# A change to a kernel

A Trainium2 kernel in raw Bass. Each change is traced through the code before it is run; then its result is given, and at the end why.

## The inputs

From the reference program:

~~~python
D_MODEL = 1024
BATCH = 1
SEQ = 1024
DEPTH = 2
DEC_BATCH = 8
DEC_SEQ = 8
PAST_LEN = 4096
PAGE_SIZE = 128
HEAD_DIM = 64
A_HEADS = 8
A_KV_HEADS = 2
A_GROUP = A_HEADS // A_KV_HEADS
A_WINDOW = 128
A_Q = A_HEADS * HEAD_DIM
A_KV = A_KV_HEADS * HEAD_DIM
B_WIDTH = D_MODEL // 2
CONV_WIDTH = 3
C_WIDTH = D_MODEL // 2
POOL_WINDOWS = (2, 4, 8, 16)
C_GROUPS = len(POOL_WINDOWS)
C_GROUP_WIDTH = C_WIDTH // C_GROUPS
POOL_MAX = max(POOL_WINDOWS)
D_HEADS = 8
D_QKV = D_HEADS * HEAD_DIM
D_BRANCHES = ((128, 1), (512, 4), (2048, 16))
D_WINDOW_MAX = max(w for w, _ in D_BRANCHES)
EVEN_IN = A_Q + 2 * A_KV + 3 * B_WIDTH
EVEN_MIX = A_Q + B_WIDTH
ODD_IN = C_WIDTH + 3 * D_QKV
ODD_MIX = C_WIDTH + D_QKV
D_MLP = 4 * D_MODEL
N_EVEN = (DEPTH + 1) // 2
N_ODD = DEPTH // 2
DEEPNORM_ALPHA = (2 * DEPTH) ** 0.25
DEEPNORM_BETA = (8 * DEPTH) ** -0.25
LN_EPS = 1e-5
kernel_name = "hybrid_swa_conv_pool_dilated_step"
~~~

The reference program's inputs, by name, type and shape:

~~~text
x_prompt: float32 [1, 1024, 1024]
x_sample: float32 [8, 8, 1024]
cache_a_k: float32 [1, 8, 128, 2, 64]
cache_a_v: float32 [1, 8, 128, 2, 64]
state_b_conv: float32 [1, 8, 2, 512]
state_c_pool: float32 [1, 8, 15, 512]
cache_d_k: float32 [1, 8, 2048, 8, 64]
cache_d_v: float32 [1, 8, 2048, 8, 64]
even_w_in: float32 [1, 1024, 2304]
even_b_in: float32 [1, 2304]
a_sinks: float32 [1, 8]
b_conv_w: float32 [1, 3, 512]
even_w_out: float32 [1, 1024, 1024]
even_b_out: float32 [1, 1024]
odd_w_in: float32 [1, 1024, 2048]
odd_b_in: float32 [1, 2048]
c_w_group: float32 [1, 4, 128, 128]
c_scale: float32 [1, 512]
odd_w_out: float32 [1, 1024, 1024]
odd_b_out: float32 [1, 1024]
mlp_w1: float32 [2, 1024, 4096]
mlp_w2: float32 [2, 4096, 1024]
ln1_g: float32 [2, 1024]
ln1_b: float32 [2, 1024]
ln2_g: float32 [2, 1024]
ln2_b: float32 [2, 1024]
~~~

## The kernel

This version passes the check below. Parts that the changes do not touch are left out, as marked.

~~~python
import numpy as np
import concourse.bass as bass
from concourse import mybir
from contextlib import ExitStack
P = 128
D_MODEL, SEQ, DEC_BATCH, DEC_SEQ = 1024, 1024, 8, 8
NS = DEC_BATCH * DEC_SEQ
NT = SEQ + NS
KC = D_MODEL // P
HD = 64
A_HEADS, A_WINDOW = 8, 128
B_WIDTH, CONV_W = 512, 3
D_HEADS = 8
D_BRANCHES = ((128, 1), (512, 4), (2048, 16))
D_WINDOW = 2048
POOL_WINDOWS = (2, 4, 8, 16)
POOL_HIST = 15
ALPHA = float(4 ** 0.25)
EPS = 1e-5
QSCALE = HD ** -0.5
NEG = -1.0e30
N_HB = 8
GROUP = ((0, 384), (384, 384), (768, 320))
TILE_COLS = P
N_TILES = 9
EVEN_IN, EVEN_OUT, MLP_TILES, ODD_IN, ODD_OUT = 18, 8, 64, 16, 8
T_EIN = 0
T_EOUT = T_EIN + EVEN_IN
T_MLP = (T_EOUT + EVEN_OUT, T_EOUT + EVEN_OUT + MLP_TILES + ODD_IN + ODD_OUT)
T_OIN = T_MLP[0] + MLP_TILES
T_OOUT = T_OIN + ODD_IN
W_TILES = T_MLP[1] + MLP_TILES
NSLOT = 4
NRAW = 2
C_EBIN = 0
C_CONV = C_EBIN + EVEN_IN
C_EBOUT = C_CONV + CONV_W * 4
C_OBIN = C_EBOUT + KC
C_CSCALE = C_OBIN + ODD_IN
C_OBOUT = C_CSCALE + 4
C_LNG = C_OBOUT + KC
C_LNB = C_LNG + 4 * KC
N_COLS = C_LNB + 4 * KC
U_EIN = 0
U_EOUT = U_EIN + 3 * EVEN_IN
U_MLP = (U_EOUT + 3 * EVEN_OUT, U_EOUT + 3 * EVEN_OUT + N_HB * 24 + 3 * ODD_IN + 12 + 3 * ODD_OUT)
U_OIN = U_MLP[0] + N_HB * 24
U_OOUT = U_OIN + 3 * ODD_IN + 12
H_UNITS = 12 * N_HB
BACK_CHUNKS = ((0, 1, 2), (3, 4, 5), (6, 7))
FRONT_AT = {8 * (g + 1) + 2 * tt: (g, tt) for g in range(3) for tt in range(3)}
SCALE_AT = {v + 2: gt for v, gt in FRONT_AT.items()}
BACK_AT = {8 * (g + 1) + 7 + p: (g, (2 * p, 2 * p + 1)) for g in range(3) for p in range(4)}
XS_IN, XS_MIX0, XS_LN0, XS_LN1, XS_MIX1, XS_LN2 = 0, 3, 6, 30, 54, 57
XS_LN = (XS_LN0, XS_LN1, XS_LN2)
NB_D = 10
KEYS_D = NB_D * P + NS
COPY_PARTS = 12
PAIRS_D = 4
STEPS_D = 8 * PAIRS_D
PER_SEQ = STEPS_D // DEC_BATCH
QB_ORDER = (7, 0, 6, 1, 5, 2, 4, 3)
N_JOBS_A = 17
def build(nc, io):
    F32, F32R = mybir.dt.float32, mybir.dt.float32r
    ALU, ACT, AX = mybir.AluOpType, mybir.ActivationFunctionType, mybir.AxisListType
    ctx = ExitStack()
    with ctx:
        place = [nc.sbuf_base + (-nc.sbuf_base) % 64]
        def at(name, shape, dtype, offset):
            return nc.alloc_sbuf_tensor_at(name, shape, dtype, offset=offset)
# ... lines 72 to 80 left out
        R = KC * NT * 4
        o_xr, o_hr, o_xs = room(R), room(R), room(2 * R)
        o_ws, o_wr, o_scr = room(NSLOT * 8192), room(NRAW * 4096), room(18432)
        X = at("X", [P, KC, NT], F32, o_xr)
        XS = at("XS", [P, 2, KC, NT], F32R, o_xs)
        HID = at("HID", [P, 2, 4, NT], F32R, o_hr)
        Y = at("Y", [P, KC, NT], F32, o_hr)
        WS = at("WS", [P, NSLOT, 2, 1024], F32R, o_ws)
        WR = at("WR", [P, NRAW, 1024], F32, o_wr)
        ZN = at("ZN", [P, 3, 1024], F32, o_scr)
        ZE = at("ZE", [P, 3, 1024], F32, o_hr)
        RT = at("RT", [P, 2, 384], F32, o_scr + 12288)
        ST = at("ST", [P, 2, 384], F32, o_scr + 15360)
        q = o_xr
        KCT = at("KCT", [P, DEC_BATCH, P], F32, q)
        VCA = at("VCA", [P, DEC_BATCH, P], F32, q + 4096)
        BAS = at("BAS", [P, 4, 192], F32, q + 8192)
        QS = at("QS", [P, DEC_BATCH, 4, DEC_SEQ], F32, q + 11264)
        VNA = at("VNA", [P, P], F32, q + 12288)
        KTA = at("KTA", [P, NT], F32, q + 3 * 4 * NT)
        VA = at("VA", [P, 8, P], F32, q + 4 * 4 * NT)
        CB = at("CB", [P, 2 + SEQ], F32, q + 21504)
        CV = at("CV", [P, NT], F32, q + 25632)
        HT = at("HT", [P, NT], F32, q + 29984)
        SMA = at("SMA", [P, 4, 256], F32, o_scr)
        PTA = at("PTA", [P, 8, P], F32, o_scr + 4096)
        BA = at("BA", [P, 2, 4, 256], F32, o_scr + 10240)
        VT0 = at("VT0", [P, 2, 384], F32, o_scr)
        KTD = at("KTD", [P, 4, NT], F32, o_xr)
        VD = at("VD", [P, 8, 512], F32, o_xr + R // 2)
        PA = at("PA", [P, 16 + SEQ], F32, o_scr)
        PB = at("PB", [P, 16 + SEQ], F32, o_scr + 4160)
        PO = at("PO", [P, NT], F32, o_scr + 8320)
        SA = at("SA", [P, DEC_BATCH, 23], F32, o_scr + 12672)
        SB = at("SB", [P, DEC_BATCH, 23], F32, o_scr + 13408)
        VT1 = at("VT1", [P, 2, 384], F32, o_scr + 14144)
        TH = at("TH", [P, 2, 2, SEQ], F32, o_ws)
        SMB = at("SMB", [P, 2, 2, SEQ], F32, o_xs)
        SML = at("SML", [P, 2, 2, SEQ // 2], F32, o_xs + 16384)
# ... lines 120 to 122 left out
        VCD = at("VCD", [P, NB_D, 512], F32, o_xs + 45056)
        PTL = at("PTL", [P, 8, P], F32, o_xs + 65536)
        PTB = at("PTB", [P, 16, P], F32, o_wr)
        SMS = at("SMS", [P, KEYS_D], F32, o_scr)
        PTS = at("PTS", [P, NB_D + 1, P], F32, o_scr + 5376)
        BS = at("BS", [P, KEYS_D], F32, o_scr + 11008)
        BNEW = at("BNEW", [P, DEC_BATCH, NS], F32, o_scr + 16384)
        QBD = at("QBD", [P, 2, 4, 32], F32, o_xr + 33792)
        IDN = small("IDN", [P, P])
        COLS = small("COLS", [P, N_COLS])
        SINK = small("SINK", [P, 12])
        RC = small("RC", [P, 4, 16])
        CS = small("CS", [P, 4, DEC_BATCH, 2 + DEC_SEQ])
        BCO = small("BCO", [P, 4, 2])
        KN = small("KN", [NS, 512])
        VN = small("VN", [NS, 512])
        US = small("US", [P, 4, DEC_BATCH, POOL_HIST + DEC_SEQ])
        UO = small("UO", [P, 4, POOL_HIST])
        BNS = small("BNS", [P, 12])
        MV = small("MV", [P, 2, 2])
        NM = small("NM", [P, 2])
        EPSC = small("EPSC", [P, 1])
        SD = small("SD", [P, 2])
        RS = small("RS", [P, 2])
        NW = small("NW", [P, 2])
        NSINK = small("NSINK", [P, 12])
        MXS = small("MXS", [P, 3])
        MNA = small("MNA", [P, 2, 2])
        MND = small("MND", [P, 4, 2])
        SMU = small("SMU", [P, 4, 2])
        RDD = small("RDD", [P, 4, 2])
        SUS = small("SUS", [P, 1])
        RDS = small("RDS", [P, 1])
        MNS = small("MNS", [P, 4])
        DS = small("DS", [P, 4])
        ES = small("ES", [P, 4])
        SUM = small("SUM", [P, 4])
        RD = small("RD", [P, 4])
        o_gw = room(2048)
        GW = at("GW", [P, 4, P], F32, o_gw)
        OS = small("OS", [P, P])
        assert place[0] <= nc.sbuf_top, (place[0], nc.sbuf_top)
        PS = ctx.enter_context(nc.psum_tensor("PS", [P, 8, 512], F32))
        def bank(b, n=512):
            return PS[:, b, 0:n]
        def sem(name):
            return ctx.enter_context(nc.semaphore(name))
# ... lines 170 to 178 left out
        p_mm, p_evac = sem("p_mm"), sem("p_evac")
        h_mm, h_evac, h_sq, hid_hi, hid_ready = sem("h_mm"), sem("h_evac"), sem("h_sq"), sem("hid_hi"), sem("hid_ready")
        x_hi, x_split, res_ready = sem("x_hi"), sem("x_split"), sem("res_ready")
        ft_mm, mv_ready, std_ready, rs_ready, zn_ready = (sem("ft_mm"), sem("mv_ready"), sem("std_ready"),
                                                          sem("rs_ready"), sem("zn_ready"))
        bt_mm, b_evac, b_hi, b_evac_odd = sem("bt_mm"), sem("b_evac"), sem("b_hi"), sem("b_evac_odd")
        dve_link, vt_mm, vt_evac = sem("dve_link"), sem("vt_mm"), sem("vt_evac")
# ... lines 186 to 196 left out
        copied, stored_a, stored_d, stored_y = sem("copied"), sem("stored_a"), sem("stored_d"), sem("stored_y")
        stored_s = sem("stored_s")
        def back_bank(l, g, k):
            return (2, 3, 6, 7)[k % 4] if (l, g) == (3, 2) else 2 + k % 2
        def rows_out(l, g):
            return ZE if (l, g) == (3, 2) else ZN
        def high_by_vector(l, g):
            return l % 2 == 0 and g > 0
        def rows_in(l, t):
            b = 0 if t % 2 else 6 if t >= 6 and l % 2 == 0 else 4
            return PS[:, b:b + 2, :].rearrange("p a b -> p (a b)")
        def col(i, n=P):
            return COLS[0:n, i:i + 1]
        def tile_rows(t):
            return NS if t == N_TILES - 1 else P
        def job_a(n):
            pair, qb = divmod(n, 8)
            if n == N_JOBS_A - 1:
                return 0, 0, 192, 2, 0
            return (pair, qb, P, 1, 0) if qb == 0 else (pair, qb, 2 * P, 2, (qb - 1) * P)
# ... lines 217 to 231 left out
        PIECES_S = (4, 4, 2)
        KCS = (KC0, KC1, KC2)
# ... lines 234 to 257 left out
        def _(sp):
            def weight(t, first=0):
                if t >= NRAW:
                    sp.wait_ge(w_split, t - NRAW + 1)
                sp.dma_start(WR[:, t % NRAW, :], io["w"][t, :, :]).then_inc(w_in[t % NRAW], 16)
            def weight_loop(i, t0, j):
                t = 8 * i + (t0 + j)
                sp.wait_ge(w_split, t - NRAW + 1)
                sp.dma_start(WR[:, (t0 + j) % NRAW, :],
                             io["w"][bass.ds(t, 1), :, :].rearrange("a p n -> (a p) n")).then_inc(w_in[(t0 + j) % NRAW], 16)
# ... lines 268 to 383 left out
            for g, (c0, gw) in enumerate(GROUP):
                sp.wait_ge(b_evac, 72 + 8 * (g + 1) - (4 if g == 2 else 0))
                if g == 2:
                    sp.wait_ge(b_evac_odd, 4)
                sp.dma_start(io["y"][:, :, c0:c0 + gw], X[:, :, c0:c0 + gw]).then_inc(stored_y, 16)
            sp.wait_ge(stored_y, 48)
            sp.wait_ge(stored_a, 16 * 23)
            sp.wait_ge(stored_s, 16 * 21)
            sp.wait_ge(copied, 16 * (2 + 2 * N_HB * COPY_PARTS))
        @block.gpsimd
        def _(pool):
            def rest(slot, raw, hi):
                pool.wait_ge(w_hi, hi)
                pool.tensor_tensor(WS[:, slot, 1, :], WR[:, raw, :], WS[:, slot, 0, :].bitcast(F32),
                                   ALU.subtract).then_inc(w_split, 1)
            def one(t):
                rest(t % NSLOT, t % NRAW, t + 1)
            def ln_low(l, phase, quarter):
                if quarter < 3:
                    g = phase - 2
                    c0, gw = GROUP[g]
                    for k in BACK_CHUNKS[quarter]:
                        pool.wait_ge(b_hi, 24 * l + 8 * g + k + 1)
                        pool.tensor_tensor(XS[:, 1, k, c0:c0 + gw], X[:, k, c0:c0 + gw],
                                           XS[:, 0, k, c0:c0 + gw].bitcast(F32), ALU.subtract).then_inc(x_split, 1)
            def between(l, t0):
                for j in range(4):
                    one(t0 + j)
                    ln_low(l, 2, j)
                for phase in (3, 4):
                    for j in range(4):
                        ln_low(l, phase, j)
            def mlp(l):
                t0 = T_MLP[l]
                between(2 * l, t0)
                with pool.Fori(0, N_HB - 1) as i:
                    for j in range(8):
                        t = t0 + 4 + j
                        rest(t % NSLOT, t % NRAW, 8 * i + (t + 1))
                for j in range(4):
                    one(t0 + 60 + j)
            for t in range(T_MLP[0]):
                one(t)
            mlp(0)
            between(1, T_OIN)
            for t in range(T_OIN + 4, T_MLP[1]):
                one(t)
            mlp(1)
        @block.scalar
        def _(act):
# ... lines 434 to 436 left out
            def split_high(stage, src):
                for g, (c0, gw) in enumerate(GROUP):
                    if stage == 0:
                        act.wait_ge(x_in[g], 16)
                    if stage == 1:
                        act.wait_ge(p_evac, U_EOUT - 6 + 2 * (g + 1))
                    for k in (0, KC // 2):
                        if stage == 0 and g == 0 and k:
                            act.wait_ge(x_in0b, 16)
                        act.activation(XS[:, 0, k:k + KC // 2, c0:c0 + gw], src[:, k:k + KC // 2, c0:c0 + gw],
                                       ACT.Copy).then_inc(x_hi, 1)
# ... lines 448 to 456 left out
            def ln_weave(l, v):
                if v in BACK_AT:
                    g, chunks = BACK_AT[v]
                    c0, gw = GROUP[g]
                    chunks = [k for k in chunks if (l, g) != (3, 2) or k % 2 == 0]
                    for k in chunks:
                        act.wait_ge(bt_mm, 24 * l + 8 * g + k + 1)
                        act.activation(X[:, k, c0:c0 + gw], bank(back_bank(l, g, k), gw), ACT.Identity,
                                       scale=col(C_LNG + KC * l + k), bias=col(C_LNB + KC * l + k)).then_inc(b_evac, 1)
                    for k in chunks:
                        if l < 3 and not high_by_vector(l, g):
                            act.wait_ge(b_evac, 24 * l + 8 * g + k + 1)
                            act.activation(XS[:, 0, k, c0:c0 + gw], X[:, k, c0:c0 + gw], ACT.Copy).then_inc(b_hi, 1)
                if v in SCALE_AT:
                    g, tt = SCALE_AT[v]
                    n = 9 * l + 3 * g + tt
                    r = tile_rows(3 * g + tt)
                    act.wait_ge(rs_ready, n + 1)
                    if n >= 3:
                        act.wait_ge(bt_mm, 24 * l + 8 * g - (8 if (l, g) == (3, 2) else 0))
                    act.activation(rows_out(l, g)[0:r, tt, :], rows_in(l, 3 * g + tt)[0:r, :], ACT.Identity,
                                   scale=RS[0:r, n % 2:n % 2 + 1], bias=NM[0:r, n % 2:n % 2 + 1]).then_inc(zn_ready, 1)
                if v in FRONT_AT:
                    g, tt = FRONT_AT[v]
                    n = 9 * l + 3 * g + tt
                    r = tile_rows(3 * g + tt)
                    act.wait_ge(mv_ready, n + 1)
                    act.activation(SD[0:r, n % 2:n % 2 + 1], MV[0:r, n % 2, 1:2], ACT.Sqrt,
                                   bias=EPSC[0:r, :]).then_inc(std_ready, 1)
            def v_evac(n, g, dst, last):
                act.wait_ge(vt_mm, n + 1)
                b = PS[:, 4 + n % 2, 0:384].rearrange("p (t f) -> p t f", t=3)
                if g < 2:
                    act.activation(dst, b, ACT.Copy).then_inc(vt_evac, 1)
                else:
                    act.activation(dst, b[:, 0:2, :], ACT.Copy)
                    act.activation(last, b[0:NS, 2, :], ACT.Copy).then_inc(vt_evac, 1)
# ... lines 494 to 540 left out
            def hidden_super(l, i, weave, copy):
                for g, (c0, gw) in enumerate(GROUP):
                    for j in range(4):
                        u = 4 * g + j
                        n = 12 * i + (H_UNITS * l + u)
                        if weave is not None and g < 2:
                            ln_weave(weave, 24 + 2 * u)
                        act.wait_ge(h_mm, n + 1)
                        act.activation(RT[:, u % 2, 0:gw], bank(4 + u % 2, gw), ACT.Relu).then_inc(h_evac, 1)
                        act.wait_ge(h_evac, n + 1)
                        if not (isinstance(n, int) and n < 2):
                            act.wait_ge(hid_ready, n - 1)
                        act.activation(ST[:, u % 2, 0:gw], RT[:, u % 2, 0:gw], ACT.Square).then_inc(h_sq, 1)
                        act.wait_ge(h_sq, n + 1)
                        act.activation(HID[:, 0, j, c0:c0 + gw], ST[:, u % 2, 0:gw], ACT.Copy).then_inc(hid_hi, 1)
                        cache_copy(*copy, u)
                        if weave is not None and g < 2:
                            ln_weave(weave, 24 + 2 * u + 1)
# ... lines 559 to 575 left out
            def mlp(l, name, out):
                residual(l, 0)
                residual(l, 1)
                for v in range(24):
                    ln_weave(2 * l, v)
                hidden_super(l, 0, 2 * l, (name, out, N_HB - 1))
                with act.Fori(0, N_HB - 1) as i:
                    hidden_super(l, i + 1, None, (name, out, i))
                for v in range(24):
                    ln_weave(2 * l + 1, v)
# ... lines 586 to 670 left out
            for v in range(24, 40):
                ln_weave(3, v)
        @block.vector
        def _(dve):
            links = [0]
            def link(ins):
                links[0] += 1
                ins.then_inc(dve_link, 1)
                dve.wait_ge(dve_link, links[0])
# ... lines 680 to 691 left out
            def w_high(t):
                dve.wait_ge(w_in[t % NRAW], 16 * (t // NRAW + 1))
                dve.tensor_copy(WS[:, t % NSLOT, 0, :], WR[:, t % NRAW, :]).then_inc(w_hi, 1)
# ... lines 695 to 697 left out
            def ln_weave(l, v):
                if v in BACK_AT and high_by_vector(l, BACK_AT[v][0]):
                    g, chunks = BACK_AT[v]
                    c0, gw = GROUP[g]
                    for k in chunks:
                        dve.wait_ge(b_evac, 24 * l + 8 * g + k + 1)
                        dve.tensor_copy(XS[:, 0, k, c0:c0 + gw], X[:, k, c0:c0 + gw]).then_inc(b_hi, 1)
                if v in FRONT_AT:
                    g, tt = FRONT_AT[v]
                    n = 9 * l + 3 * g + tt
                    r, e = tile_rows(3 * g + tt), slice(n % 2, n % 2 + 1)
                    FT = rows_in(l, 3 * g + tt)
                    if n >= 2:
                        dve.wait_ge(zn_ready, n - 1)
                    dve.wait_ge(ft_mm, n + 1)
                    dve.bn_stats(BNS[0:r, 0:6], FT[0:r, 0:512])
                    link(dve.bn_stats(BNS[0:r, 6:12], FT[0:r, 512:1024]))
                    dve.bn_aggr(MV[0:r, n % 2, :], BNS[0:r, :]).then_inc(mv_ready, 1)
                    dve.wait_ge(std_ready, n + 1)
                    link(dve.reciprocal(RS[0:r, e], SD[0:r, e]))
                    link(dve.scalar_tensor_tensor(out=NW[0:r, e], in0=MV[0:r, n % 2, 1:2], scalar=EPS, in1=RS[0:r, e],
                                                  op0=ALU.add, op1=ALU.mult))
                    link(dve.scalar_tensor_tensor(out=NW[0:r, e], in0=NW[0:r, e], scalar=-0.5, in1=RS[0:r, e],
                                                  op0=ALU.mult, op1=ALU.mult))
                    link(dve.scalar_tensor_tensor(out=RS[0:r, e], in0=NW[0:r, e], scalar=1.5, in1=RS[0:r, e],
                                                  op0=ALU.add, op1=ALU.mult))
                    dve.scalar_tensor_tensor(out=NM[0:r, e], in0=MV[0:r, n % 2, 0:1], scalar=-1.0, in1=RS[0:r, e],
                                             op0=ALU.mult, op1=ALU.mult).then_inc(rs_ready, 1)
            def taken(u):
                return bank(6 + u % 2)
            w_high(0)
# ... lines 729 to 880 left out
            def down_super(l, i, weave, first=False):
                for g, (c0, gw) in enumerate(GROUP):
                    for m in range(8):
                        v = 8 * g + m
                        dve.wait_ge(p_mm, 24 * i + (U_MLP[l] + v + 1))
                        if first:
                            dve.scalar_tensor_tensor(out=X[:, m, c0:c0 + gw], in0=X[:, m, c0:c0 + gw], scalar=ALPHA,
                                                     in1=taken(v)[:, 0:gw], op0=ALU.mult, op1=ALU.add).then_inc(p_evac, 1)
                        else:
                            dve.tensor_tensor(X[:, m, c0:c0 + gw], X[:, m, c0:c0 + gw], taken(v)[:, 0:gw],
                                              ALU.add).then_inc(p_evac, 1)
                        if g == 2 and m % 2 == 1:
                            if weave is None:
                                w_high_loop(i, T_MLP[l] + m // 2 + 2 * NSLOT)
                            elif l == 0:
                                w_high(T_OIN + m // 2)
                        if weave is not None:
                            ln_weave(weave, v)
            def mlp(l):
                hidden_low(l, 0, 2 * l)
                dve.wait_ge(x_split, XS_LN[2 * l] + 24)
                down_super(l, 0, None, True)
                hidden_low(l, 1, None)
                with dve.Fori(1, N_HB - 1) as i:
                    down_super(l, i, None)
                    hidden_low(l, i + 1, None)
                down_super(l, N_HB - 1, 2 * l + 1)
# ... lines 908 to 1056 left out
            for v in range(24, 40):
                ln_weave(3, v)
            c0, gw = GROUP[2]
            for k in range(1, KC, 2):
                dve.wait_ge(bt_mm, 88 + k + 1)
                dve.tensor_scalar(X[:, k, c0:c0 + gw], bank(back_bank(3, 2, k), gw), col(C_LNG + KC * 3 + k),
                                  col(C_LNB + KC * 3 + k), ALU.mult, ALU.add).then_inc(b_evac_odd, 1)
        @block.tensor
        def _(pe):
            def product(out, slot, off, nk, src, g, done, second=None, middle=None):
                c0, gw = GROUP[g]
                n = 0
                for k in range(nk):
                    if second is not None and k == nk // 2:
                        pe.wait_ge(second, 1)
                    if middle is not None and k == nk // 2:
                        middle()
                    for a, b in ((0, 0), (1, 0), (0, 1)):
                        last = pe.matmul(out[:, 0:gw], WS[:, slot, a, (off + k) * P:(off + k + 1) * P],
                                         src[:, b, k, c0:c0 + gw], start=(n == 0), stop=(n == 3 * nk - 1))
                        n += 1
                last.then_inc(done, 1)
            def unit(u, t, g, middle=None):
# ... lines 1080 to 1083 left out
                product(bank(6 + u % 2), t % NSLOT, 0, KC, XS, g, p_mm, None if u else x_split, middle)
            def ln_weave(l, v, group_done):
                if v in BACK_AT:
                    g, chunks = BACK_AT[v]
                    for k in chunks:
                        n = 24 * l + 8 * g + k
                        if k == 0:
                            pe.wait_ge(zn_ready, 9 * l + 3 * g + 3)
                        if (l, g) == (3, 2) and k >= 4:
                            pe.wait_ge(b_evac_odd if k % 2 else b_evac, (k - 3) // 2 if k % 2 else 88 + k // 2 - 1)
                        elif (l, g) == (3, 2):
                            pe.wait_ge(b_evac, 88)
                        elif n >= 2:
                            pe.wait_ge(b_evac, n - 1)
                        for tt in range(3):
                            r = tile_rows(3 * g + tt)
                            last = pe.transpose(PS[:, back_bank(l, g, k), tt * P:tt * P + r],
                                                rows_out(l, g)[0:r, tt, k * P:k * P + P],
                                                IDN[0:r, 0:r])
                        last.then_inc(bt_mm, 1)
                if v in FRONT_AT:
                    g, tt = FRONT_AT[v]
                    t = 3 * g + tt
                    r = tile_rows(t)
                    if tt == 0:
                        pe.wait_ge(p_evac, group_done[g])
                    if t >= 2:
                        pe.wait_ge(zn_ready, 9 * l + t - 1)
                    elif t == 0 and l % 2:
                        pe.wait_ge(h_evac, H_UNITS * (l + 1) // 2)
                    FT = rows_in(l, t)
                    for k in range(KC):
                        last = pe.transpose(FT[0:r, k * P:k * P + P], X[:, k, t * P:t * P + r], IDN[:, :])
                    last.then_inc(ft_mm, 1)
            def v_transpose(n, src, gw):
                if n >= 2:
                    pe.wait_ge(vt_evac, n - 1)
                for tt in range(3):
                    r = min(P, gw - tt * P)
                    last = pe.transpose(PS[0:r, 4 + n % 2, tt * P:tt * P + P], src[:, tt * P:tt * P + r], IDN[:, :])
                last.then_inc(vt_mm, 1)
# ... lines 1125 to 1237 left out
            def hidden_super(l, i, weave, done):
                t0 = T_MLP[l]
                for g in range(3):
                    if weave is not None:
                        pe.wait_ge(x_split, XS_LN[2 * l] + 8 * (g + 1))
                        if g == 0:
                            pe.wait_ge(zn_ready, 18 * l + 5)
                    for j in range(4):
                        u = 4 * g + j
                        n = 12 * i + (H_UNITS * l + u)
                        if g == 0:
                            pe.wait_ge(w_split, 8 * i + (t0 + j + 1))
                        if not (isinstance(n, int) and n < 2):
                            pe.wait_ge(h_evac, n - 1)
                        woven = weave is not None and g < 2
                        v = 24 + 2 * u
                        product(bank(4 + u % 2), (t0 + j) % NSLOT, 0, KC, XS, g, h_mm, None,
                                (lambda: ln_weave(weave, v, done)) if woven else None)
                        if woven:
                            ln_weave(weave, v + 1, done)
            def down_super(l, i, weave):
                t0 = T_MLP[l] + 4
                done = [U_MLP[l] + 24 * (N_HB - 1) + 8 * g + 8 for g in range(3)]
                for g in range(3):
                    pe.wait_ge(hid_ready, 12 * i + (H_UNITS * l + 4 * g + 4))
                    for j in range(4):
                        if g == 0:
                            pe.wait_ge(w_split, 8 * i + (t0 + j + 1))
                        for mm in range(2):
                            v = 8 * g + 2 * j + mm
                            pe.wait_ge(p_evac, 24 * i + (U_MLP[l] + v - 1))
                            product(bank(6 + v % 2), (t0 + j) % NSLOT, 4 * mm, 4, HID, g, p_mm)
                            if weave is not None:
                                ln_weave(weave, v, done)
                return done
            def mlp(l, done):
                hidden_super(l, 0, 2 * l, done)
                with pe.Fori(0, N_HB - 1) as i:
                    down_super(l, i, None)
                    hidden_super(l, i + 1, None, None)
                return down_super(l, N_HB - 1, 2 * l + 1)
# ... lines 1279 to 1422 left out
            for v in range(24, 40):
                ln_weave(3, v, done)
def slopes(n):
    return 2.0 ** (-8.0 * np.arange(1, n + 1) / n)
def dilated(dist):
    n = sum(((dist >= 0) & (dist <= w) & (dist % d == 0)).astype(np.float64) for w, d in D_BRANCHES)
    return np.where(n > 0, np.log(np.maximum(n, 1)), NEG)
# ... lines 1430 to 1439 left out
    for half in range(2):
# ... lines 1441 to 1467 left out
def kernel(x_prompt, x_sample, cache_a_k, cache_a_v, state_b_conv, state_c_pool, cache_d_k, cache_d_v,
# ... lines 1469 to 1473 left out
    A = np.asarray
    B = DEC_BATCH
# ... lines 1476 to 1482 left out
    def down_tiles(w):
        return A(w).reshape(4, P, 4, 2, P).transpose(2, 1, 3, 0, 4).reshape(4, P, 1024)
# ... lines 1485 to 1496 left out
    def columns(*vs):
        return [A(v).reshape(-1, P).T for v in vs]
    cols = np.concatenate(columns(A(even_b_in)[0][order], A(b_conv_w)[0], even_b_out, A(odd_b_in)[0][oorder], c_scale,
                                  odd_b_out, ln1_g[0], ln2_g[0], ln1_g[1], ln2_g[1],
                                  ln1_b[0], ln2_b[0], ln1_b[1], ln2_b[1]), 1)
# ... lines 1502 to 1514 left out
        gw=A(c_w_group)[0].transpose(1, 0, 2),
# ... lines 1516 to 1524 left out
    io = {k: nc.dram_tensor("in_" + k, v.shape, F32, kind="ExternalInput").ap() for k, v in ins.items()}
    io.update({k: nc.dram_tensor("out_" + k, v, F32, kind="ExternalOutput").ap() for k, v in outs.items()})
    io["spill"] = nc.dram_tensor("spill", (P, KC, NT), F32, kind="Internal").ap()
# ... lines 1528 to 1542 left out
~~~

## The check

Each version is built for the chip and then run in the instruction-level simulator with its race detector on. The run must end, and the outputs must be finite and agree with the reference within bounds. A version can fail by a data race, a semaphore race, a deadlock, NaN or inf, wrong values, a read of memory that it has not written, or a refusal by the build. The simulator fills memory that was never written with NaN and refuses most reads of bytes that still belong to an earlier tile.

## Change 1, to the kernel above

~~~diff
--- before.py
+++ after.py
@@ -23,6 +23,7 @@
 GROUP = ((0, 384), (384, 384), (768, 320))
 TILE_COLS = P
 N_TILES = 9
+LAST_C, LAST_D = (768, 192), (960, 128)
 EVEN_IN, EVEN_OUT, MLP_TILES, ODD_IN, ODD_OUT = 18, 8, 64, 16, 8
 T_EIN = 0
 T_EOUT = T_EIN + EVEN_IN
@@ -88,7 +89,7 @@
         WS = at("WS", [P, NSLOT, 2, 1024], F32R, o_ws)
         WR = at("WR", [P, NRAW, 1024], F32, o_wr)
         ZN = at("ZN", [P, 3, 1024], F32, o_scr)
-        ZE = at("ZE", [P, 3, 1024], F32, o_hr)
+        ZE = at("ZE", [P, N_TILES, 1024], F32, o_xs)
         RT = at("RT", [P, 2, 384], F32, o_scr + 12288)
         ST = at("ST", [P, 2, 384], F32, o_scr + 15360)
         q = o_xr
@@ -182,6 +183,7 @@
         ft_mm, mv_ready, std_ready, rs_ready, zn_ready = (sem("ft_mm"), sem("mv_ready"), sem("std_ready"),
                                                           sem("rs_ready"), sem("zn_ready"))
         bt_mm, b_evac, b_hi, b_evac_odd = sem("bt_mm"), sem("b_evac"), sem("b_hi"), sem("b_evac_odd")
+        d_half, zn_half = sem("d_half"), sem("zn_half")
         dve_link, vt_mm, vt_evac = sem("dve_link"), sem("vt_mm"), sem("vt_evac")
         kn_mm, kn_evac = sem("kn_mm"), sem("kn_evac")
         sa_mm, sa_min, sa_exp, sa_prob, pta_mm, pta_evac = (sem("sa_mm"), sem("sa_min"), sem("sa_exp"),
@@ -196,10 +198,10 @@
         bco_ready, uo_ready, po_ready = sem("bco_ready"), sem("uo_ready"), sem("po_ready")
         copied, stored_a, stored_d, stored_y = sem("copied"), sem("stored_a"), sem("stored_d"), sem("stored_y")
         stored_s = sem("stored_s")
-        def back_bank(l, g, k):
-            return (2, 3, 6, 7)[k % 4] if (l, g) == (3, 2) else 2 + k % 2
-        def rows_out(l, g):
-            return ZE if (l, g) == (3, 2) else ZN
+        def back_bank(k):
+            return 2 + k % 2
+        def rows_out(l, g, tt, r):
+            return ZE[0:r, 3 * g + tt, :] if l == 3 else ZN[0:r, tt, :]
         def high_by_vector(l, g):
             return l % 2 == 0 and g > 0
         def rows_in(l, t):
@@ -207,8 +209,10 @@
             return PS[:, b:b + 2, :].rearrange("p a b -> p (a b)")
         def col(i, n=P):
             return COLS[0:n, i:i + 1]
-        def tile_rows(t):
-            return NS if t == N_TILES - 1 else P
+        def tile_at(l, t):
+            if l == 3 and t >= 7:
+                return ((LAST_C[0] + P, LAST_C[1] - P), LAST_D)[t - 7]
+            return t * P, (NS if t == N_TILES - 1 else P)
         def job_a(n):
             pair, qb = divmod(n, 8)
             if n == N_JOBS_A - 1:
@@ -381,12 +385,14 @@
                     weight_loop(i, T_MLP[1] + 4, j)
             for t in range(W_TILES - 4, W_TILES):
                 weight(t)
-            for g, (c0, gw) in enumerate(GROUP):
-                sp.wait_ge(b_evac, 72 + 8 * (g + 1) - (4 if g == 2 else 0))
-                if g == 2:
-                    sp.wait_ge(b_evac_odd, 4)
+            for g, (c0, gw) in enumerate(GROUP[:2]):
+                sp.wait_ge(b_evac, 72 + 8 * (g + 1))
                 sp.dma_start(io["y"][:, :, c0:c0 + gw], X[:, :, c0:c0 + gw]).then_inc(stored_y, 16)
-            sp.wait_ge(stored_y, 48)
+            for (c0, gw), k0, nk, even, odd in ((LAST_C, 0, 8, 92, 4), (LAST_D, 0, 4, 94, 6), (LAST_D, 4, 4, 96, 8)):
+                sp.wait_ge(b_evac, even)
+                sp.wait_ge(b_evac_odd, odd)
+                sp.dma_start(io["y"][:, k0:k0 + nk, c0:c0 + gw], X[:, k0:k0 + nk, c0:c0 + gw]).then_inc(stored_y, 16)
+            sp.wait_ge(stored_y, 80)
             sp.wait_ge(stored_a, 16 * 23)
             sp.wait_ge(stored_s, 16 * 21)
             sp.wait_ge(copied, 16 * (2 + 2 * N_HB * COPY_PARTS))
@@ -454,35 +460,39 @@
             act.dma_start(GW[:, :, :], io["gw"][:, :, :]).then_inc(gw_in, 16)
             act.dma_start(io["a_ks"][:, 0:A_WINDOW - DEC_SEQ, :], io["cache_a_k"][:, DEC_SEQ:, :]).then_inc(copied, 16)
             act.dma_start(io["a_vs"][:, 0:A_WINDOW - DEC_SEQ, :], io["cache_a_v"][:, DEC_SEQ:, :]).then_inc(copied, 16)
+            def ln_affine(k, src, c0, gw, l):
+                return act.activation(X[:, k, c0:c0 + gw], src, ACT.Identity,
+                                      scale=col(C_LNG + KC * l + k), bias=col(C_LNB + KC * l + k))
+            def ln_back(l, g, chunks):
+                c0, gw = GROUP[g]
+                for k in chunks:
+                    act.wait_ge(bt_mm, 24 * l + 8 * g + k + 1)
+                    ln_affine(k, bank(back_bank(k), gw), c0, gw, l).then_inc(b_evac, 1)
+                for k in chunks:
+                    if l < 3 and not high_by_vector(l, g):
+                        act.wait_ge(b_evac, 24 * l + 8 * g + k + 1)
+                        act.activation(XS[:, 0, k, c0:c0 + gw], X[:, k, c0:c0 + gw], ACT.Copy).then_inc(b_hi, 1)
+            def ln_scale(l, g, tt):
+                n = 9 * l + 3 * g + tt
+                r = tile_at(l, 3 * g + tt)[1]
+                act.wait_ge(rs_ready, n + 1)
+                if n >= 3 and l < 3:
+                    act.wait_ge(bt_mm, 24 * l + 8 * g)
+                act.activation(rows_out(l, g, tt, r), rows_in(l, 3 * g + tt)[0:r, :], ACT.Identity,
+                               scale=RS[0:r, n % 2:n % 2 + 1], bias=NM[0:r, n % 2:n % 2 + 1]).then_inc(zn_ready, 1)
+            def ln_root(l, g, tt):
+                n = 9 * l + 3 * g + tt
+                r = tile_at(l, 3 * g + tt)[1]
+                act.wait_ge(mv_ready, n + 1)
+                act.activation(SD[0:r, n % 2:n % 2 + 1], MV[0:r, n % 2, 1:2], ACT.Sqrt,
+                               bias=EPSC[0:r, :]).then_inc(std_ready, 1)
             def ln_weave(l, v):
                 if v in BACK_AT:
-                    g, chunks = BACK_AT[v]
-                    c0, gw = GROUP[g]
-                    chunks = [k for k in chunks if (l, g) != (3, 2) or k % 2 == 0]
-                    for k in chunks:
-                        act.wait_ge(bt_mm, 24 * l + 8 * g + k + 1)
-                        act.activation(X[:, k, c0:c0 + gw], bank(back_bank(l, g, k), gw), ACT.Identity,
-                                       scale=col(C_LNG + KC * l + k), bias=col(C_LNB + KC * l + k)).then_inc(b_evac, 1)
-                    for k in chunks:
-                        if l < 3 and not high_by_vector(l, g):
-                            act.wait_ge(b_evac, 24 * l + 8 * g + k + 1)
-                            act.activation(XS[:, 0, k, c0:c0 + gw], X[:, k, c0:c0 + gw], ACT.Copy).then_inc(b_hi, 1)
+                    ln_back(l, *BACK_AT[v])
                 if v in SCALE_AT:
-                    g, tt = SCALE_AT[v]
-                    n = 9 * l + 3 * g + tt
-                    r = tile_rows(3 * g + tt)
-                    act.wait_ge(rs_ready, n + 1)
-                    if n >= 3:
-                        act.wait_ge(bt_mm, 24 * l + 8 * g - (8 if (l, g) == (3, 2) else 0))
-                    act.activation(rows_out(l, g)[0:r, tt, :], rows_in(l, 3 * g + tt)[0:r, :], ACT.Identity,
-                                   scale=RS[0:r, n % 2:n % 2 + 1], bias=NM[0:r, n % 2:n % 2 + 1]).then_inc(zn_ready, 1)
+                    ln_scale(l, *SCALE_AT[v])
                 if v in FRONT_AT:
-                    g, tt = FRONT_AT[v]
-                    n = 9 * l + 3 * g + tt
-                    r = tile_rows(3 * g + tt)
-                    act.wait_ge(mv_ready, n + 1)
-                    act.activation(SD[0:r, n % 2:n % 2 + 1], MV[0:r, n % 2, 1:2], ACT.Sqrt,
-                                   bias=EPSC[0:r, :]).then_inc(std_ready, 1)
+                    ln_root(l, *FRONT_AT[v])
             def v_evac(n, g, dst, last):
                 act.wait_ge(vt_mm, n + 1)
                 b = PS[:, 4 + n % 2, 0:384].rearrange("p (t f) -> p t f", t=3)
@@ -581,7 +591,7 @@
                 hidden_super(l, 0, 2 * l, (name, out, N_HB - 1))
                 with act.Fori(0, N_HB - 1) as i:
                     hidden_super(l, i + 1, None, (name, out, i))
-                for v in range(24):
+                for v in range(16 if l else 24):
                     ln_weave(2 * l + 1, v)
             mlp(0, "cache_d_k", "d_ks")
             for v in range(24, 40):
@@ -668,8 +678,35 @@
             act.wait_ge(pt_evac, len(turn))
             split_high(2, Y)
             mlp(1, "cache_d_v", "d_vs")
-            for v in range(24, 40):
-                ln_weave(3, v)
+            def last_c(k):
+                act.wait_ge(bt_mm, 88 + k + 1)
+                ln_affine(k, bank((2, 3, 0, 1)[k % 4], LAST_C[1]), *LAST_C, 3).then_inc(b_evac, 1)
+            ln_back(3, 0, (2, 3))
+            ln_root(3, 1, 0)
+            ln_back(3, 0, (4, 5))
+            ln_scale(3, 1, 0)
+            ln_back(3, 0, (6, 7))
+            for tt in (1, 2):
+                ln_root(3, 1, tt)
+                ln_scale(3, 1, tt)
+            ln_root(3, 2, 0)
+            ln_scale(3, 2, 0)
+            ln_back(3, 1, (0, 1))
+            ln_back(3, 1, (2, 3))
+            ln_root(3, 2, 1)
+            ln_scale(3, 2, 1)
+            ln_back(3, 1, (4, 5))
+            ln_back(3, 1, (6, 7))
+            last_c(0)
+            last_c(2)
+            ln_root(3, 2, 2)
+            last_c(4)
+            last_c(6)
+            act.wait_ge(rs_ready, 36)
+            act.activation(ZE[:, 8, 0:512], bank(6), ACT.Identity, scale=RS[:, 1:2], bias=NM[:, 1:2]).then_inc(zn_ready, 1)
+            for k in range(0, KC, 2):
+                act.wait_ge(bt_mm, 96 + k // 4 + 1)
+                ln_affine(k, PS[:, 4 + k // 4, k % 4 * P:k % 4 * P + P], *LAST_D, 3).then_inc(b_evac, 1)
         @block.vector
         def _(dve):
             links = [0]
@@ -703,26 +740,33 @@
                         dve.wait_ge(b_evac, 24 * l + 8 * g + k + 1)
                         dve.tensor_copy(XS[:, 0, k, c0:c0 + gw], X[:, k, c0:c0 + gw]).then_inc(b_hi, 1)
                 if v in FRONT_AT:
-                    g, tt = FRONT_AT[v]
-                    n = 9 * l + 3 * g + tt
-                    r, e = tile_rows(3 * g + tt), slice(n % 2, n % 2 + 1)
-                    FT = rows_in(l, 3 * g + tt)
-                    if n >= 2:
-                        dve.wait_ge(zn_ready, n - 1)
+                    ln_stats(l, *FRONT_AT[v])
+            def ln_stats(l, g, tt):
+                n = 9 * l + 3 * g + tt
+                r, e = tile_at(l, 3 * g + tt)[1], slice(n % 2, n % 2 + 1)
+                last = (l, g, tt) == (3, 2, 2)
+                FT = PS[:, 6:8, :].rearrange("p a b -> p (a b)") if last else rows_in(l, 3 * g + tt)
+                if n >= 2:
+                    dve.wait_ge(zn_ready, n - 1)
+                if last:
+                    dve.wait_ge(d_half, 1)
+                else:
                     dve.wait_ge(ft_mm, n + 1)
-                    dve.bn_stats(BNS[0:r, 0:6], FT[0:r, 0:512])
-                    link(dve.bn_stats(BNS[0:r, 6:12], FT[0:r, 512:1024]))
-                    dve.bn_aggr(MV[0:r, n % 2, :], BNS[0:r, :]).then_inc(mv_ready, 1)
-                    dve.wait_ge(std_ready, n + 1)
-                    link(dve.reciprocal(RS[0:r, e], SD[0:r, e]))
-                    link(dve.scalar_tensor_tensor(out=NW[0:r, e], in0=MV[0:r, n % 2, 1:2], scalar=EPS, in1=RS[0:r, e],
-                                                  op0=ALU.add, op1=ALU.mult))
-                    link(dve.scalar_tensor_tensor(out=NW[0:r, e], in0=NW[0:r, e], scalar=-0.5, in1=RS[0:r, e],
-                                                  op0=ALU.mult, op1=ALU.mult))
-                    link(dve.scalar_tensor_tensor(out=RS[0:r, e], in0=NW[0:r, e], scalar=1.5, in1=RS[0:r, e],
-                                                  op0=ALU.add, op1=ALU.mult))
-                    dve.scalar_tensor_tensor(out=NM[0:r, e], in0=MV[0:r, n % 2, 0:1], scalar=-1.0, in1=RS[0:r, e],
-                                             op0=ALU.mult, op1=ALU.mult).then_inc(rs_ready, 1)
+                dve.bn_stats(BNS[0:r, 0:6], FT[0:r, 0:512])
+                if last:
+                    dve.wait_ge(ft_mm, n + 1)
+                link(dve.bn_stats(BNS[0:r, 6:12], FT[0:r, 512:1024]))
+                dve.bn_aggr(MV[0:r, n % 2, :], BNS[0:r, :]).then_inc(mv_ready, 1)
+                dve.wait_ge(std_ready, n + 1)
+                link(dve.reciprocal(RS[0:r, e], SD[0:r, e]))
+                link(dve.scalar_tensor_tensor(out=NW[0:r, e], in0=MV[0:r, n % 2, 1:2], scalar=EPS, in1=RS[0:r, e],
+                                              op0=ALU.add, op1=ALU.mult))
+                link(dve.scalar_tensor_tensor(out=NW[0:r, e], in0=NW[0:r, e], scalar=-0.5, in1=RS[0:r, e],
+                                              op0=ALU.mult, op1=ALU.mult))
+                link(dve.scalar_tensor_tensor(out=RS[0:r, e], in0=NW[0:r, e], scalar=1.5, in1=RS[0:r, e],
+                                              op0=ALU.add, op1=ALU.mult))
+                dve.scalar_tensor_tensor(out=NM[0:r, e], in0=MV[0:r, n % 2, 0:1], scalar=-1.0, in1=RS[0:r, e],
+                                         op0=ALU.mult, op1=ALU.mult).then_inc(rs_ready, 1)
             def taken(u):
                 return bank(6 + u % 2)
             w_high(0)
@@ -879,7 +923,7 @@
                         if weave is not None and g < 2:
                             ln_weave(weave, 24 + 2 * u + 1)
             def down_super(l, i, weave, first=False):
-                for g, (c0, gw) in enumerate(GROUP):
+                for g, (c0, gw) in enumerate(GROUP[:2] if weave == 3 else GROUP):
                     for m in range(8):
                         v = 8 * g + m
                         dve.wait_ge(p_mm, 24 * i + (U_MLP[l] + v + 1))
@@ -1054,17 +1098,38 @@
             for s in range(2):
                 out_super(1, s)
             mlp(1)
-            for v in range(24, 40):
-                ln_weave(3, v)
-            c0, gw = GROUP[2]
+            def last_sum(m):
+                c0, gw = LAST_C
+                dve.wait_ge(p_mm, U_MLP[1] + 24 * (N_HB - 1) + 16 + m + 1)
+                dve.tensor_tensor(X[:, m, c0:c0 + gw], X[:, m, c0:c0 + gw], taken(m)[:, 0:gw], ALU.add).then_inc(p_evac, 1)
+            def ln_affine(k, src, c0, gw):
+                dve.tensor_scalar(X[:, k, c0:c0 + gw], src, col(C_LNG + KC * 3 + k), col(C_LNB + KC * 3 + k),
+                                  ALU.mult, ALU.add).then_inc(b_evac_odd, 1)
+            last_sum(0)
+            ln_stats(3, 1, 0)
+            last_sum(1)
+            last_sum(2)
+            ln_stats(3, 1, 1)
+            for m in (3, 4, 5):
+                last_sum(m)
+            ln_stats(3, 1, 2)
+            for m in (6, 7):
+                last_sum(m)
+            for tt in range(3):
+                ln_stats(3, 2, tt)
+            dve.wait_ge(rs_ready, 36)
+            dve.tensor_scalar(ZE[:, 8, 512:1024], bank(7), MV[:, 1, 0:1], RS[:, 1:2], ALU.subtract, ALU.mult)\
+               .then_inc(zn_half, 1)
             for k in range(1, KC, 2):
                 dve.wait_ge(bt_mm, 88 + k + 1)
-                dve.tensor_scalar(X[:, k, c0:c0 + gw], bank(back_bank(3, 2, k), gw), col(C_LNG + KC * 3 + k),
-                                  col(C_LNB + KC * 3 + k), ALU.mult, ALU.add).then_inc(b_evac_odd, 1)
+                ln_affine(k, bank((2, 3, 0, 1)[k % 4], LAST_C[1]), *LAST_C)
+            for k in range(1, KC, 2):
+                dve.wait_ge(bt_mm, 96 + k // 4 + 1)
+                ln_affine(k, PS[:, 4 + k // 4, k % 4 * P:k % 4 * P + P], *LAST_D)
         @block.tensor
         def _(pe):
-            def product(out, slot, off, nk, src, g, done, second=None, middle=None):
-                c0, gw = GROUP[g]
+            def product(out, slot, off, nk, src, cols, done, second=None, middle=None):
+                c0, gw = cols
                 n = 0
                 for k in range(nk):
                     if second is not None and k == nk // 2:
@@ -1081,40 +1146,37 @@
                     pe.wait_ge(w_split, t + 1)
                 if u >= 2:
                     pe.wait_ge(p_evac, u - 1)
-                product(bank(6 + u % 2), t % NSLOT, 0, KC, XS, g, p_mm, None if u else x_split, middle)
+                product(bank(6 + u % 2), t % NSLOT, 0, KC, XS, GROUP[g], p_mm, None if u else x_split, middle)
+            def ln_back(l, g, chunks):
+                for k in chunks:
+                    n = 24 * l + 8 * g + k
+                    if k == 0:
+                        pe.wait_ge(zn_ready, 9 * l + 3 * g + 3)
+                    if n >= 2:
+                        pe.wait_ge(b_evac, n - 1)
+                    for tt in range(3):
+                        r = tile_at(l, 3 * g + tt)[1]
+                        last = pe.transpose(PS[:, back_bank(k), tt * P:tt * P + r],
+                                            rows_out(l, g, tt, r)[:, k * P:k * P + P], IDN[0:r, 0:r])
+                    last.then_inc(bt_mm, 1)
+            def ln_front(l, g, tt, group_done):
+                t = 3 * g + tt
+                x0, r = tile_at(l, t)
+                if tt == 0:
+                    pe.wait_ge(p_evac, group_done[g])
+                if t >= 2:
+                    pe.wait_ge(zn_ready, 9 * l + t - 1)
+                elif t == 0 and l % 2:
+                    pe.wait_ge(h_evac, H_UNITS * (l + 1) // 2)
+                FT = rows_in(l, t)
+                for k in range(KC):
+                    last = pe.transpose(FT[0:r, k * P:k * P + P], X[:, k, x0:x0 + r], IDN[:, :])
+                last.then_inc(ft_mm, 1)
             def ln_weave(l, v, group_done):
                 if v in BACK_AT:
-                    g, chunks = BACK_AT[v]
-                    for k in chunks:
-                        n = 24 * l + 8 * g + k
-                        if k == 0:
-                            pe.wait_ge(zn_ready, 9 * l + 3 * g + 3)
-                        if (l, g) == (3, 2) and k >= 4:
-                            pe.wait_ge(b_evac_odd if k % 2 else b_evac, (k - 3) // 2 if k % 2 else 88 + k // 2 - 1)
-                        elif (l, g) == (3, 2):
-                            pe.wait_ge(b_evac, 88)
-                        elif n >= 2:
-                            pe.wait_ge(b_evac, n - 1)
-                        for tt in range(3):
-                            r = tile_rows(3 * g + tt)
-                            last = pe.transpose(PS[:, back_bank(l, g, k), tt * P:tt * P + r],
-                                                rows_out(l, g)[0:r, tt, k * P:k * P + P],
-                                                IDN[0:r, 0:r])
-                        last.then_inc(bt_mm, 1)
+                    ln_back(l, *BACK_AT[v])
                 if v in FRONT_AT:
-                    g, tt = FRONT_AT[v]
-                    t = 3 * g + tt
-                    r = tile_rows(t)
-                    if tt == 0:
-                        pe.wait_ge(p_evac, group_done[g])
-                    if t >= 2:
-                        pe.wait_ge(zn_ready, 9 * l + t - 1)
-                    elif t == 0 and l % 2:
-                        pe.wait_ge(h_evac, H_UNITS * (l + 1) // 2)
-                    FT = rows_in(l, t)
-                    for k in range(KC):
-                        last = pe.transpose(FT[0:r, k * P:k * P + P], X[:, k, t * P:t * P + r], IDN[:, :])
-                    last.then_inc(ft_mm, 1)
+                    ln_front(l, *FRONT_AT[v], group_done)
             def v_transpose(n, src, gw):
                 if n >= 2:
                     pe.wait_ge(vt_evac, n - 1)
@@ -1251,14 +1313,14 @@
                             pe.wait_ge(h_evac, n - 1)
                         woven = weave is not None and g < 2
                         v = 24 + 2 * u
-                        product(bank(4 + u % 2), (t0 + j) % NSLOT, 0, KC, XS, g, h_mm, None,
+                        product(bank(4 + u % 2), (t0 + j) % NSLOT, 0, KC, XS, GROUP[g], h_mm, None,
                                 (lambda: ln_weave(weave, v, done)) if woven else None)
                         if woven:
                             ln_weave(weave, v + 1, done)
             def down_super(l, i, weave):
                 t0 = T_MLP[l] + 4
                 done = [U_MLP[l] + 24 * (N_HB - 1) + 8 * g + 8 for g in range(3)]
-                for g in range(3):
+                for g in range(2 if weave == 3 else 3):
                     pe.wait_ge(hid_ready, 12 * i + (H_UNITS * l + 4 * g + 4))
                     for j in range(4):
                         if g == 0:
@@ -1266,7 +1328,7 @@
                         for mm in range(2):
                             v = 8 * g + 2 * j + mm
                             pe.wait_ge(p_evac, 24 * i + (U_MLP[l] + v - 1))
-                            product(bank(6 + v % 2), (t0 + j) % NSLOT, 4 * mm, 4, HID, g, p_mm)
+                            product(bank(6 + v % 2), (t0 + j) % NSLOT, 4 * mm, 4, HID, GROUP[g], p_mm)
                             if weave is not None:
                                 ln_weave(weave, v, done)
                 return done
@@ -1420,8 +1482,67 @@
             pe.wait_ge(od_evac, STEPS_D)
             pe.wait_ge(pt_evac, len(turn))
             done = mlp(1, out_projection(1, T_OOUT, U_OOUT, XS_MIX1))
-            for v in range(24, 40):
-                ln_weave(3, v, done)
+            t0, u0 = T_MLP[1] + 4 * (2 * N_HB - 1), U_MLP[1] + 24 * (N_HB - 1)
+            def last_unit(m):
+                pe.wait_ge(p_evac, u0 + 16 + m - 1)
+                product(bank(6 + m % 2), (t0 + m // 2) % NSLOT, 4 * (m % 2), 4, HID, LAST_C, p_mm)
+            def last_rows(j):
+                c0, r = LAST_D
+                b, half = 6 + j // 2, j % 2
+                if half == 0:
+                    pe.wait_ge(p_evac, u0 + 23 + j // 2)
+                    for i in range(4):
+                        pe.matmul(PS[:, b, i * P:i * P + P], X[:, 2 * j + i, c0:c0 + r], IDN[:, :],
+                                  start=(i == 0), stop=False)
+                for k in range(4):
+                    for x, w in ((0, 0), (0, 1), (1, 0)):
+                        last = pe.matmul(PS[:, b, 256 * half:256 * half + 256], HID[:, x, k, c0:c0 + r],
+                                         WS[:, (t0 + j) % NSLOT, w, :].rearrange("p (m k f) -> p m k f", m=2, k=4)[:, :, k, :],
+                                         start=False, stop=(half == 1 and k == 3 and (x, w) == (1, 0)))
+                if half:
+                    last.then_inc(ft_mm if j == 3 else d_half, 1)
+            pe.wait_ge(hid_ready, H_UNITS * 2)
+            last_unit(0)
+            ln_back(3, 0, (2, 3))
+            ln_front(3, 1, 0, done)
+            last_unit(1)
+            ln_back(3, 0, (4, 5))
+            last_unit(2)
+            ln_back(3, 0, (6, 7))
+            ln_front(3, 1, 1, done)
+            for m in (3, 4, 5):
+                last_unit(m)
+            ln_front(3, 1, 2, done)
+            last_unit(6)
+            last_unit(7)
+            ln_front(3, 2, 0, done)
+            last_rows(0)
+            ln_back(3, 1, (0, 1))
+            ln_back(3, 1, (2, 3))
+            ln_front(3, 2, 1, done)
+            last_rows(1)
+            ln_back(3, 1, (4, 5))
+            ln_back(3, 1, (6, 7))
+            last_rows(2)
+            last_rows(3)
+            pe.wait_ge(zn_ready, 35)
+            for k in range(KC):
+                if k < 2:
+                    pe.wait_ge(b_evac, 88)
+                if k >= 4:
+                    pe.wait_ge(b_evac_odd if k % 2 else b_evac, (k - 3) // 2 if k % 2 else 88 + k // 2 - 1)
+                for x0, tt, r in ((0, 0, P), (P, 1, LAST_C[1] - P)):
+                    last = pe.transpose(PS[:, (2, 3, 0, 1)[k % 4], x0:x0 + r], ZE[0:r, 6 + tt, k * P:k * P + P], IDN[0:r, 0:r])
+                last.then_inc(bt_mm, 1)
+            for half in range(2):
+                if half:
+                    pe.wait_ge(zn_half, 1)
+                else:
+                    pe.wait_ge(zn_ready, 36)
+                for i in range(4):
+                    last = pe.transpose(PS[:, 4 + half, i * P:i * P + P],
+                                        ZE[:, 8, (4 * half + i) * P:(4 * half + i + 1) * P], IDN[:, :])
+                last.then_inc(bt_mm, 1)
 def slopes(n):
     return 2.0 ** (-8.0 * np.arange(1, n + 1) / n)
 def dilated(dist):
~~~

### Trace

1. Diff in order.
- `LAST_C` (768..960) and `LAST_D` (960..1088) split group 2.
- `ZE` becomes `[P, 9, 1024]` F32 at `o_xs`, 36864 bytes.
- New semaphores `d_half` and `zn_half`.
- `back_bank(k)` uses banks 2 and 3. `rows_out` gives layer 3 one `ZE` row per tile. `tile_at` makes tile 7 (896, 64) and tile 8 (960, 128).
- SP: five y stores, `stored_y` 80.
- ACT: helpers are split out, the layer 3 weave stops at v=15, and an explicit tail follows.
- DVE: `ln_stats`, `last_sum`, half of `ZE` row 8, odd affines.
- PE: `product` takes columns; `last_unit`, `last_rows`, explicit tail.

2. Does `ZE` overlay live bytes? `XS` takes 2R = 69632 bytes, so `ZE` covers its first 36864. The last XS readers are the hidden products. The layer 3 tile 0 front waits `h_evac` at `H_UNITS * 4 // 2` = 192, which is every hidden unit, and ACT raises `h_evac` only after `h_mm`. The first `ZE` write needs `rs_ready` 28, which follows that front. This closes. Rows are distinct, so dropping the `bt_mm` wait for l=3 loses no reuse guard.

3. Weave bounds. FRONT for g=0 is at 8, 10, 12, SCALE at 10, 12, 14, and BACK (0,1) at 15. ACT stops at v<16, and PE and DVE run two groups (v 0..15), so all three stop at the same place. The removed group 2 wait on `hid_ready` returns as `hid_ready` 192.

4. Product counts. With u0 = U_MLP[1]+168, groups 0 and 1 bring `p_evac` to u0+16. `last_unit(m)` waits u0+15+m and DVE waits `p_mm` u0+17+m, so bank 6+m%2 has been drained by then. The sum ends at u0+24, which `ln_front(3, 2, 0)` waits for as `done[2]`.

5. Could the new interleaving deadlock? After front 3, DVE's `ln_stats(3,1,0)` needs ACT's root, which sits after back (2,3), and PE issued that back earlier. `last_unit(3)` needs `last_sum(1)`, after those stats. `last_unit(5)` needs `last_sum(3)`, after `ln_stats(3,1,1)`, whose front precedes units 3 to 5. Front 5 needs `zn_ready` 31, front 6 needs 32, front 7 needs 33; ACT's scales supply them in that order. Back g=1 needs 33, from `ln_scale(3,1,2)`, before ACT waits for that back. No cycle.

6. `last_rows`. j=0 writes X chunks 0..3 into bank 6 through IDN; j=2 writes chunks 4..7 into bank 7. `p_evac` u0+23 and u0+24 free the banks. The weight view `(m k f)` at k yields two 128-column chunks, matching the old offset `(4*mm+k)*P`; the output is 256 columns at 256*half. These are chunks 2j and 2j+1, as required. `start` is set only for i=0, so the bits are cleared once. The other identity writes overwrite, and the weight products add. The Trainium skill's PSUM page says `last_mm` has no observable effect, so a stop on the second half alone does not alter the sums. LAST_D of X got no final-pass addition, so the residual is counted once.

7. Statistics for tile 8. `d_half` 1 completes bank 6, since matmuls complete in order; `ft_mm` 36 completes bank 7. n=35 uses slot 1, last used by n=33, and `zn_ready` 34 guards it. After `rs_ready` 36 ACT reads bank 6 and DVE reads bank 7: separate banks. `MV[:, 1, 0:1]` and `RS[:, 1:2]` are written and ordered.

8. LAST_C return. Banks are 2, 3, 0, 1 by k%4. `b_evac` 88 frees 2 and 3, `zn_ready` 35 frees 0 and 1. k=4 waits `b_evac` 89, k=6 90, k=5 odd 1, k=7 odd 2, each the previous user. Even chunks go to ACT and odd to DVE, always in different banks. ACT's root for n=35 comes after `last_c(2)`, which needs no odd evacuation, so DVE can proceed.

9. LAST_D return. PE fills bank 4 with four 128-column transposes, `bt_mm` 97, then bank 5, `bt_mm` 98. Row 8 halves are guarded by `zn_ready` 36 and `zn_half` 1. Banks 4 and 5 were released by tile 6, `zn_ready` 34.

10. Who reads bank 4 then? ACT: `for k in range(0, KC, 2)` with `PS[:, 4 + k // 4, ...]`, k=0 and 2 at columns 0..127 and 256..383. DVE: `for k in range(1, KC, 2)`, the same bank expression, k=1 and 3 at columns 128..255 and 384..511. Both wait only for `bt_mm` 97. Is there a wait between them? ACT raises `b_evac` and DVE raises `b_evac_odd`, and neither waits for the other's count here. DVE's prior LAST_C chunk 7 and ACT's `ZE` write both precede the transposes or run beside them, and do not order these reads. Bank 5 has the same pair, ACT k=4, 6 and DVE k=5, 7, at 98.

11. Does a read against a read matter? They touch different bytes, so ordinary overlap would not see it. The Trainium skill's PSUM page states that ScalarE reading with VectorE reading one bank and quadrant raises `PSUM_COLLISION`, disjoint columns included, and that the readers mostly get wrong data. All 128 partitions are read by both, so all four quadrants are shared. Released by one increment, the two engines reach the bank together. Whether the detector reports read pairs is the one open point; its bank conflict class covers this if it follows the chip.

12. Stores. `b_evac` 92 with odd 4, 94 with 6 and 96 with 8 match four `last_c`, then two and two. Columns 0..1088 are covered, and 5*16 = 80.

13. Left out: `hidden_low`, `out_super`, `group_product` and other bodies; no finding uses them.

14. Weighing. Space, counts, order and arithmetic close. What remains is the unordered ACT and DVE access to banks 4 and 5 in the final affine, met at the very end; every other ACT and DVE pairing in this tail is separated by bank. A bank conflict is the forecast, with a pass possible if read pairs are not reported.

Verdict before the run: it fails with a data race (chance of passing: 42 in 100).

### Result

The version failed with a data race.

~~~text
PsumBankConflict: PSUM bank conflict (core 0): Activation READ(PS) and the earlier DVE READ(PS) both use PSUM bank 4, partitions 0-31, and nothing orders them: the earlier instruction is DVE instruction #2028 and engine Activation is only synchronized with DVE instructions through #2024.
Prior Instruction I-5873 : DVE TensorScalarPtr wait:S[bt_mm]>=97 out=[dt.float32@X_49_set+4224:[[8704, 128], [1, 128]]] in=[dt.float32@PS_set+2432:[[4096, 128], [1, 128]], dt.float32@COLS_96_set+93:[[130, 128], [1, 1]], dt.float32@COLS_96_set+125:[[130, 128], [1, 1]]] op0=AluOpType.mult reverse0=False op1=AluOpType.add reverse1=False apply_transpose=False is_tensor_scalar_addr=False is_scalar_tensor_tensor=False is_tensor_tensor_scan=False negate_second_output=False  update:S[b_evac_odd]++1
Current Instruction I-2901 : ACT Activation wait:S[bt_mm]>=97 out=[dt.float32@X_49_set+960:[[8704, 128], [1, 128]]] in=[dt.float32@PS_set+2048:[[4096, 128], [1, 128]], dt.float32@COLS_96_set+122:[[130, 128], [1, 1]], dt.float32@COLS_96_set+90:[[130, 128], [1, 1]], 0] func=ActivationFunctionType.Identity  update:S[b_evac]++1
~~~

## Trying a fix

Steps 10 and 11 found this: ACT's read at PS+2048 is chunk 0, DVE's at PS+2432 chunk 3, both bank 4 behind `bt_mm` 97. Bank 5 has the same pair. A repair must give each bank one reader, and the LAST_D stores must follow the new counts.

~~~diff
--- before.py
+++ after.py
@@ -389,5 +389,5 @@
                 sp.wait_ge(b_evac, 72 + 8 * (g + 1))
                 sp.dma_start(io["y"][:, :, c0:c0 + gw], X[:, :, c0:c0 + gw]).then_inc(stored_y, 16)
-            for (c0, gw), k0, nk, even, odd in ((LAST_C, 0, 8, 92, 4), (LAST_D, 0, 4, 94, 6), (LAST_D, 4, 4, 96, 8)):
+            for (c0, gw), k0, nk, even, odd in ((LAST_C, 0, 8, 92, 4), (LAST_D, 0, 4, 96, 4), (LAST_D, 4, 4, 96, 8)):
                 sp.wait_ge(b_evac, even)
                 sp.wait_ge(b_evac_odd, odd)
@@ -705,5 +705,5 @@
             act.wait_ge(rs_ready, 36)
             act.activation(ZE[:, 8, 0:512], bank(6), ACT.Identity, scale=RS[:, 1:2], bias=NM[:, 1:2]).then_inc(zn_ready, 1)
-            for k in range(0, KC, 2):
+            for k in range(KC // 2):
                 act.wait_ge(bt_mm, 96 + k // 4 + 1)
                 ln_affine(k, PS[:, 4 + k // 4, k % 4 * P:k % 4 * P + P], *LAST_D, 3).then_inc(b_evac, 1)
@@ -1124,5 +1124,5 @@
                 dve.wait_ge(bt_mm, 88 + k + 1)
                 ln_affine(k, bank((2, 3, 0, 1)[k % 4], LAST_C[1]), *LAST_C)
-            for k in range(1, KC, 2):
+            for k in range(KC // 2, KC):
                 dve.wait_ge(bt_mm, 96 + k // 4 + 1)
                 ln_affine(k, PS[:, 4 + k // 4, k % 4 * P:k % 4 * P + P], *LAST_D)
~~~

ACT now reads only bank 4 for chunks 0 to 3 after `bt_mm` 97, and DVE only bank 5 for chunks 4 to 7 after 98. Totals stay `b_evac` 96 and `b_evac_odd` 8, so the first LAST_D store waits for 96 and 4, the second for 96 and 8. No space changes. The remaining risk is a late fault or wrong values in the new tile 8 arithmetic, which the stop hid; its counts and columns close on recount. Chance of passing: 88 in 100.

The patched version passed the check.

The run confirms that one reader per bank, with the stores' new counts, passes the check; it was not run on a chip. The patch cures the fault and adds no wait between ACT and DVE. One reader per bank is not the only repair, so "must" before the patch is too strict: ordering the two engines' reads of each bank by a wait would remove the same fault. The patch gives up the parity split for `LAST_D`: both engines no longer share the work on chunks 0 to 3, DVE starts LAST_D only at `bt_mm` 98, and the first LAST_D store waits for `b_evac` 96. No hunk was tested alone.

## Why change 1 failed

The deciding rule is the Trainium skill's PSUM page: ScalarE and VectorE must not overlap on one bank and quadrant, reads included, even at disjoint columns. Before the change, `(2, 3, 6, 7)[k % 4]` gave even chunks banks 2 and 6 and odd chunks banks 3 and 7, so parity also separated the banks. The page reports `PSUM_COLLISION` and mostly wrong read data, so a chip is harmed whenever the reads overlap (this kernel on a chip: not run).

The trace in hindsight. The forecast was right, and by the true cause. Steps 10 and 11 decided it, and the first run settles step 11's open point: the checker does report read pairs.

Step 14 is false in "every other ACT and DVE pairing in this tail is separated by bank". For tile 8, DVE's `bn_stats` and ACT's `ZE` write both read bank 6, separated by `rs_ready` 36; tiles 3 to 7 share banks likewise between `ln_stats` and `ln_scale`. Step 11's "reach the bank together" is a guess: the message shows only missing order, between DVE's second read (k = 3) and ACT's first (k = 0). The patched version passed with the rest of the tail unchanged, which agrees with the trace's other counts.

To carry over. When a change splits PSUM evacuation between ScalarE and VectorE, compute the bank of each engine's chunks: packing several chunks into one bank makes a parity split a same-bank access. Where the two accesses share a quadrant, either give each bank to one of the two engines or order the accesses by semaphores, directly or through a third engine, even if both only read and read different columns.
